# A change to a kernel

A Trainium2 kernel in Tile. Each change is traced through the code before it is run; then its result is given, and at the end why.

## The inputs

From the reference program:

~~~python
D_MODEL = 1024
BATCH = 1
SEQ = 128
DEPTH = 2
DEC_BATCH = 1
DEC_SEQ = 512
PAST_LEN = 128
GRID_W = 64
D_MIX = D_MODEL
LRU_W = D_MIX // 2
LRU_BLOCKS = 8
LRU_BW = LRU_W // LRU_BLOCKS
LRU_CONV = 4
LRU_C = 8.0
NA_HEADS = 4
NA_HD = 64
NA_W = NA_HEADS * NA_HD
NA_ROWS = 8
NA_COLS = 16
DF_HEADS = 4
DF_HD = 32
DF_VD = 2 * DF_HD
DF_QK_W = DF_HEADS * 2 * DF_HD
DF_V_W = DF_HEADS * DF_VD
D_IN = 2 * LRU_W + 3 * NA_W + 2 * DF_QK_W + DF_V_W
D_CAT = LRU_W + NA_W + DF_V_W
D_FF = 2816
FFN_CONV = 3
QBLOCK = 128
ROPE_BASE = 10000.0
EPS = 1e-6
NEG_INF = -1e30
N_MOD = 6
kernel_name = "hybrid_diffusion_prefix_trunk_step"
~~~

The reference program's inputs, by name, type and shape:

~~~text
x_prompt: float32 [1, 128, 1024]
x_sample: float32 [1, 512, 1024]
state_lru: float32 [1, 2, 2, 512]
cache_na_k: float32 [1, 2, 4, 128, 64]
cache_na_v: float32 [1, 2, 4, 128, 64]
cache_df_k: float32 [1, 2, 4, 2, 128, 32]
cache_df_v: float32 [1, 2, 4, 128, 64]
c: float32 [1, 1024]
c_ctx: float32 [1024]
ada_w: float32 [2, 1024, 6144]
ada_b: float32 [2, 6144]
norm_mix: float32 [2, 1024]
norm_ffn: float32 [2, 1024]
w_in: float32 [2, 1024, 2560]
lru_conv_w: float32 [2, 4, 512]
lru_conv_b: float32 [2, 512]
lru_wa: float32 [2, 2, 8, 64, 64]
lru_ba: float32 [2, 2, 512]
lru_wx: float32 [2, 2, 8, 64, 64]
lru_bx: float32 [2, 2, 512]
lru_lambda: float32 [2, 2, 512]
na_q_norm: float32 [2, 64]
na_k_norm: float32 [2, 64]
na_rpb: float32 [2, 4, 15, 31]
df_q_norm: float32 [2, 32]
df_k_norm: float32 [2, 32]
df_lambda: float32 [2, 4, 32]
df_subln: float32 [2, 64]
w_out: float32 [2, 1024, 1024]
ffn_up: float32 [2, 1024, 5632]
ffn_conv_w: float32 [2, 3, 5632]
ffn_conv_b: float32 [2, 5632]
ffn_down: float32 [2, 2816, 1024]
~~~

## The kernel

This version passes the check below. Parts that the changes do not touch are left out, as marked.

~~~python
import math
from contextlib import ExitStack
import numpy as np
import concourse.bass as bass
import concourse.tile as tile
from concourse import mybir
from concourse._compat import with_exitstack
F32 = mybir.dt.float32
FR = mybir.dt.float32r
I32 = mybir.dt.int32
AF = mybir.ActivationFunctionType
OP = mybir.AluOpType
AX = mybir.AxisListType
P = 128
D = 1024
KD = D // P
TP = 128
TS = 512
T = TP + TS
NT = T // P
HALF = ((0, 256), (256, 640))
SEG = ((0, 128, 1), (128, 640, 0))
HSEG = (((0, 128, 1), (128, 256, 0)), ((256, 640, 0),))
DEPTH = 2
D_IN = 2560
FF = 2816
EPS = 1e-6
NEG = -1e30
V_ADAB, V_NMIX, V_NFFN, V_CW, V_CB, V_BA, V_BX, V_LAM, V_ST = 0, 48, 56, 64, 80, 84, 92, 100, 108
V_SUB, V_GQ, V_GK, V_R1 = 116, 117, 118, 119
V_W0, V_W1, V_W2, V_FB, V_N = 119, 163, 207, 251, 295
C_ID, C_COS, C_SIN, C_MASK, C_N = 0, 128, 256, 384, 480
# ... lines 33 to 55 left out
def dram(ap, off, dims):
    return bass.AP(tensor=ap.tensor, offset=ap.offset + off, ap=[list(d) for d in dims])
@with_exitstack
def trunk_kernel(ctx: ExitStack, tc: tile.TileContext, A, O):
    nc = tc.nc
    PS = bass.MemoryType.PSUM
    const = ctx.enter_context(tc.tile_pool(name="const", bufs=1))
    tiny = ctx.enter_context(tc.tile_pool(name="tiny", bufs=4))
    gen = ctx.enter_context(tc.tile_pool(name="gen", bufs=8))
    rawp = ctx.enter_context(tc.tile_pool(name="rawp", bufs=2))
    ring = ctx.enter_context(tc.tile_pool(name="ring", bufs=4))
# ... lines 67 to 73 stand in the diff
    def g_tile(w=T, dt=F32, name="g"):
        t = gen.tile([P, T], dt, tag="g", name=name)
        return t if w == T else t[:, :w]
    def pT_tile(w):
# ... lines 78 to 85 stand in the diff
        return ps_s.tile([P, 512], F32, tag="s", name="s")
    def copy(eng, out, in_):
        if eng == "a":
            nc.scalar.activation(out, in_, AF.Copy)
        elif eng == "v":
            nc.vector.tensor_copy(out, in_)
        else:
            nc.gpsimd.tensor_copy(out, in_)
    def sub(out, a, b, eng=None):
        (eng or nc.vector).tensor_tensor(out, a, b, op=OP.subtract)
    def rsqrt(v, n, name="rs"):
        yi = tiny.tile([P, n], I32, tag=f"yi{n}", name=name, bufs=2)
        nc.vector.tensor_scalar(yi, v.bitcast(I32), -0.5, float(0x5F3759DF), op0=OP.mult, op1=OP.add)
        y = yi.bitcast(F32)
        w = tiny.tile([P, n], F32, tag=f"yw{n}", name=name + "w", bufs=2)
        for _ in range(3):
# ... lines 102 to 107 left out
    ident = cst[:, C_ID:C_ID + P]
    ones = const.tile([P, P], F32, name="ones")
    nc.vector.memset(ones, 1.0)
    vec = [const.tile([P, V_N], F32, name=f"vec{l}") for l in range(DEPTH)]
# ... lines 112 to 119 left out
    xt = xpool.tile([P, KD, T], F32, tag="xt", name="xt")
    xd = scratch.tile([DEPTH, P, KD, T], F32, name="xd")
    ssqt = const.tile([P, T], F32, name="ssq")
    ssq = [ssqt[:, lo:hi] for lo, hi in HALF]
    nstate = const.tile([P, DEPTH, 2, 4], F32, name="nstate")
    cin = g_tile(P, name="cin")
    nc.sync.dma_start(cin[0:8], dram(A["c"], 0, ((128, 8), (1, 128))))
    nc.sync.dma_start(cin[8:16], dram(A["c_ctx"], 0, ((128, 8), (1, 128))))
    h = [hpool.tile([P, KD, T], FR, tag=f"h{i}", name=f"pre{i}").bitcast(F32).rearrange("p k t -> p (k t)")
         for i in range(2)]
    xin = [h[0][:, t * D:t * D + D] for t in range(NT)]
# ... lines 131 to 159 stand in the diff
    def ada_group(l, g, ws=None):
        acc = ps_a.tile([P, 512], F32, tag="ada", name="ada")
        for k in range(KD):
            w = ws[k] if ws else ada_load(l, g, k, raw_tile("adaw"))
            for q in range(4):
                nc.tensor.matmul(acc[32 * q:32 * q + 32], cT[:, k], w[:, q * 512:q * 512 + 512],
                                 start=(k == 0), stop=(k == KD - 1))
# ... lines 167 to 173 stand in the diff
        for s in range(2):
            nc.vector.tensor_tensor(
                o[:, :, s].rearrange("p (g u) -> p u g", u=4),
                pt.rearrange("p (u g c) -> p u g c", u=4, g=4)[:, :, :, s],
                vec[l][:, V_ADAB + g * 16:V_ADAB + g * 16 + 16].rearrange("p (g u) -> p u g", u=4), op=OP.add)
        if g in (0, 2):
            w = 0 if g == 0 else 1
            sc = mod[l][:, 8:16] if g == 0 else mod[l][:, 32:40]
            gv = vec[l][:, V_NMIX:V_NMIX + 8] if g == 0 else vec[l][:, V_NFFN:V_NFFN + 8]
            for s in range(2):
                nc.vector.scalar_tensor_tensor(scl[l][:, w, :, s], sc[:, :, s], 1.0, gv, op0=OP.add, op1=OP.mult)
    def finish(gens):
        for g in gens:
# ... lines 187 to 193 stand in the diff
        for b in range(nb):
            nc.tensor.matmul(pt[:, b:b + 1], ssq[hf][:, b * P:b * P + P], ones[:, 0:1], start=True, stop=True)
# ... lines 196 to 202 stand in the diff
            nc.tensor.matmul(rbs[hf][:, b * P:b * P + P], ones, dg, start=True, stop=True)
    def norm_apply(xt, l, which, hf, h):
        lo, hi = HALF[hf]
        sh = 0 if which == 0 else 24
        for k in range(KD):
            x = g_tile(hi - lo, name="xn")
            rb = rbs[hf][:, :hi - lo]
            hk, lk = h[0][:, k, lo:hi], h[1][:, k, lo:hi]
            if hf == 0:
                nc.vector.tensor_tensor(x, xt[:, k, lo:hi], rb, op=OP.mult)
# ... lines 213 to 216 left out
                copy("va"[k % 2], hk, x)
# ... lines 218 to 220 left out
            nc.vector.scalar_tensor_tensor(x, xt[:, k, lo:hi], scl[l][:, which, k, 0:1], rb, op0=OP.mult, op1=OP.mult)
            if k % 4 == 2:
                nc.scalar.activation(x, x, AF.Identity, bias=bs)
                copy("a", hk, x)
                sub(lk, x, hk.bitcast(F32), nc.gpsimd)
            else:
# ... lines 227 to 233 stand in the diff
    nc.vector.memset(cT, 0.0)
    sg = tiny.tile([P, 16], F32, tag="sg", name="sg")
    nc.scalar.activation(sg, pt[:, :16], AF.Sigmoid)
# ... lines 237 to 266 stand in the diff
        ab, z, r, s = w
        nc.vector.scalar_tensor_tensor(ab, vl[l], -1.0, vl[l], op0=OP.mult, op1=OP.max)
        nc.scalar.activation(z, ab, AF.Exp, scale=-1.0)
        nc.vector.tensor_scalar(r, z, 2.0, None, op0=OP.add)
        nc.vector.reciprocal(r, r)
        nc.vector.tensor_tensor(z, z, r, op=OP.mult)
        nc.vector.tensor_tensor(r, z, z, op=OP.mult)
        nc.vector.tensor_scalar(s, r, 1.0 / 15, 1.0 / 13, op0=OP.mult, op1=OP.add)
        for k in (11, 9, 7, 5, 3, 1):
            nc.vector.tensor_tensor(s, s, r, op=OP.mult)
            nc.vector.tensor_scalar(s, s, 1.0 / k, None, op0=OP.add)
        nc.vector.tensor_tensor(s, s, z, op=OP.mult)
        nc.vector.tensor_scalar(ab, vl[l], -1.0, 0.0, op0=OP.mult, op1=OP.max)
        nc.vector.scalar_tensor_tensor(ab, s, 2.0, ab, op0=OP.mult, op1=OP.add)
        nc.vector.tensor_scalar(csp[:, 0, l * 8:l * 8 + 8], ab, 8.0, None, op0=OP.mult)
        nc.vector.tensor_scalar(csp[:, 1, l * 8:l * 8 + 8], ab, -8.0, None, op0=OP.mult)
# ... lines 283 to 290 left out
        nc.vector.reduce_sum(e, pr, axis=AX.X)
# ... lines 292 to 310 left out
    def unit(src, k, eng="a"):
        wh = ring.tile([P, 1024], FR, tag="wh", name="wh")
        wl = ring.tile([P, 1024], FR, tag="wl", name="wl")
        n = int(np.prod(src.shape[1:]))
        wh, wl = [w[:, :n].rearrange("p (k c) -> p k c", k=k) for w in (wh, wl)]
# ... lines 316 to 318 left out
    def wsplit(raw, nk, ncol, by_k=False, eng="a"):
        raw = raw[:, :nk * ncol].rearrange("p (k c) -> p k c", k=nk)
# ... lines 321 to 328 left out
    def weights(src, off, row, nk, ncol, by_k=False, eng="a"):
# ... lines 330 to 346 left out
    def load_x(l):
        xt = xpool.tile([P, KD, T], F32, tag="xt", name="xt")
# ... lines 349 to 351 left out
    def write_out(xt, hf):
        for t in range(HALF[hf][0] // P, HALF[hf][1] // P):
            row = raw_tile("yo")[:, :D]
            for q in range(2):
                pt = m_tile()
# ... lines 357 to 360 left out
            nc.sync.dma_start(dram(dst, max(t - 1, 0) * P * D, ((D, P), (1, D))), row)
    def h_tiles():
        return [hpool.tile([P, KD, T], FR, tag=f"h{i}", name=f"h{i}") for i in range(2)]
    def accumulate(xt, l, gate, m, hf, ps, stats):
        lo, hi = HALF[hf]
        for a, b, s in HSEG[hf]:
            nc.vector.scalar_tensor_tensor(xt[:, m, a:b], ps[:, a - lo:b - lo], mod[l][:, gate + m, s:s + 1],
                                           xt[:, m, a:b], op0=OP.mult, op1=OP.add)
        if stats:
            if m == 0:
                nc.scalar.activation(ssq[hf], xt[:, m, lo:hi], AF.Square)
            else:
# ... lines 373 to 384 stand in the diff
        w3 = raw.rearrange("p (k c) -> p k c", k=8)
        for v in range(2):
            nc.sync.dma_start(w3[:, :, v * P:v * P + P], dram(A["ffn_up"], l * D * 2 * FF + v * FF + i * P,
                                                            ((2 * FF, P), (P * 2 * FF, 8), (1, P))))
        return wsplit(raw, 8, 256)
    def mixer(xt, l, h, mix, ada, pre):
        lam_init = 0.8 - 0.6 * math.exp(-0.3 * l)
        win = l * D * D_IN
        wo = l * D * D
        units, raw3 = pre
        def big(name, dt=F32):
            return mix.tile([P, 2, T], dt, tag="big", name=name, bufs=8)
        def zb(name, dt=F32):
            return mix.tile([P, 2, T], dt, tag="zb", name=name, bufs=3)
        def z_tile(name):
            return mix.tile([P, 256], F32, tag="z", name=name, bufs=2)
# ... lines 401 to 408 left out
        gw = ring.tile([P, 1024], F32, tag="wh", name="gw")
        gw = gw.rearrange("p (k n j) -> p k n j", k=2, n=8)
        for kd, src in enumerate((A["lru_wa"], A["lru_wx"])):
# ... lines 412 to 414 left out
        def feat_half(st, hf, use):
            lo, hi = HALF[hf]
            ps = m_tile()[:, :hi - lo]
# ... lines 418 to 430 left out
        def lru_gates(j):
            lx = glg[j]
# ... lines 433 to 435 left out
            for t, sft in ((0, -1), (2, 1), (3, 2)):
                for a, b, _ in SEG:
                    oa, ob = max(a, a - sft), min(b, b - sft)
# ... lines 439 to 441 left out
            for dr in range(2):
                n = dr * 4 + j
                for kd, vb in ((0, V_BA), (1, V_BX)):
                    for lo, hi in HALF:
                        ps = s_tile()[:, :hi - lo]
# ... lines 447 to 494 left out
        for jp in range(2):
# ... lines 496 to 508 left out
        naset = xpool.tile([P, KD * T], F32, tag="xt", name="naset")
# ... lines 510 to 518 left out
        vp = naset[:, 2816:3072]
# ... lines 520 to 527 left out
        rp = g_tile(64, name="rp")
        nc.gpsimd.memset(rp[:60], 0.0)
        nc.sync.dma_start(rp[:60, 16:47], dram(A["na_rpb"], l * 1860, ((31, 60), (1, 31))))
        rps = rp[:60]
        nc.sync.dma_start(t2d, bass.AP(tensor=rps.tensor, offset=rps.offset, ap=[list(rps.ap[0]), [1, 16], [1, 48]]))
        def cache(src, nh, hd):
            return dram(A[src], l * 32768, ((hd, P), (P * hd, nh), (1, hd)))
        kcr = g_tile(256, name="kcr")
# ... lines 536 to 541 stand in the diff
                ps = m_tile()[:, :256]
                mm3(ps, [(cols(h, k, t * P, t * P + P), w(k, 0, 256)) for k in range(KD)])
                body(t, ps)
                if t == 0:
# ... lines 546 to 551 stand in the diff
            def body(t, ps):
                copy("a", z[:, t], ps)
# ... lines 554 to 560 stand in the diff
            nc.vector.tensor_tensor(zv, zv, r[:, :, None].to_broadcast([P, NT * nh, hd]), op=OP.mult)
            return z
        def transpose2(z):
            pt = t_tile()
            for f in range(2):
                nc.tensor.transpose(pt[:, f * P:f * P + P], z[:, f * P:f * P + P], ident)
            return pt[:, :256]
        copy("v", kc, heads(transpose2(kcr), 2))
        def out_cache(name, x, nh, hd):
            nc.sync.dma_start(dram(O[name], l * 32768, ((hd, P), (P * hd, nh), (1, hd))), heads(x, nh))
# ... lines 571 to 595 stand in the diff
                out_cache("nv", vp, 4, 64)
            else:
                v = z_tile("nv")
# ... lines 599 to 605 stand in the diff
                out_cache("dk", z[:, 0], 8, 32)
            tb = rope[l][w]
            zs = z[:, 1:]
            z2 = flat(zb("z2"))[:, :4 * 256].rearrange("p (t c) -> p t c", t=4)
            i6 = zs.rearrange("p t (h a e f) -> p t h a e f", h=8, a=2, e=2)
            o6 = z2.rearrange("p t (h a e f) -> p t h a e f", h=8, a=2, e=2)
            s5 = tb[:, 1].rearrange("p t (a e f) -> p t a e f", a=2, e=2)
            for a in range(2):
                for e in range(2):
                    nc.gpsimd.tensor_tensor(o6[:, :, :, a, e], i6[:, :, :, a, 1 - e],
                                            s5[:, :, None, a, e].to_broadcast([P, 4, 8, 8]), op=OP.mult)
            z4 = zs.rearrange("p t (h d) -> p t h d", h=8)
            nc.vector.tensor_tensor(z4, z4, tb[:, 0][:, :, None, :].to_broadcast([P, 4, 8, 32]), op=OP.mult)
            nc.vector.tensor_tensor(zs, zs, z2, op=OP.add)
            return z
        def stack(src, lead):
            st = g_tile(512, FR, name="st").rearrange("p (h w d) -> p h w d", h=4, w=4)
            hi, lo = (st[:, :, 0::3], st[:, :, 1:3]) if lead else (st[:, :, 0::2], st[:, :, 1::2])
            src = heads(src, 4)[:, :, None].to_broadcast([P, 4, 2, 32])
            copy("a", hi, src)
            sub(lo, src, hi.bitcast(F32))
            pt = t_tile()
            for hc in range(4):
                nc.tensor.transpose(pt[:, hc * P:hc * P + P], st[:, hc].rearrange("p w d -> p (w d)").bitcast(F32),
                                    ident)
            return heads(pt, 4)
# ... lines 632 to 638 stand in the diff
                kf = [big("ks", FR) for _ in range(2)]
                for t in range(NT):
# ... lines 641 to 646 stand in the diff
            copy("a", dv[:, t], ps)
            if t == 0:
                out_cache("dv", dv[:, 0], 4, 64)
        def transposed(p, nch):
            pT = pT_tile(nch * P)
            for c0 in range(0, nch, 4):
                n = min(4, nch - c0)
                pt = t_tile()
                for c in range(n):
                    nc.tensor.transpose(pt[:, c * P:c * P + P], p[:, (c0 + c) * P:(c0 + c + 1) * P], ident)
                copy("a", pT[:, c0 * P:(c0 + n) * P], pt[:, :n * P])
            return pT
        def normalised(p, src, nm, sm, scale=1.0):
            nc.scalar.activation(p, src, AF.Exp, bias=nm, scale=scale, accum_out=sm)
            nc.vector.reciprocal(sm, sm)
            nc.vector.tensor_scalar(p, p, sm, None, op0=OP.mult)
        def na_prompt():
            for f in range(2):
                o = t_tile()
                for i in range(2):
                    rows = slice(i * 64, i * 64 + 64)
                    s = s_tile()[:, :P]
                    nc.tensor.matmul(s, qp[rows, f], kt[rows, f, :P], start=True, stop=True)
                    nm, sm = small("nm"), small("sm")
                    nc.vector.reduce_max(nm, s, axis=AX.X, negate=True)
                    p = g_tile(P, name="p")
# ... lines 673 to 678 stand in the diff
                for cb in range(4):
                    ty = KTYPE[cb]
                    if cb != 2:
                        for i in range(2):
                            bl = bias[:, i, :256].rearrange("p (r c) -> p r c", r=8)
                            nc.sync.dma_start(bl, dram(t2d, (f * 2 + i) * 15 * 768 + (16, 8, 0)[ty],
                                                       ((48, P), (768, 8), (1, 32))))
                            mk = cst[:, C_MASK + ty * 32:C_MASK + ty * 32 + 32]
                            nc.gpsimd.tensor_tensor(bl, bl, mk[:, None, :].to_broadcast([P, 8, 32]), op=OP.add)
                    vg = vgs[cb % 2]
                    for ck in range(2):
                        nc.sync.dma_start(vg[:, ck], dram(nvd, (ck * 256 + KOFF[cb]) * 256 + f * P,
                                                          ((16384, 4), (256, 32), (1, P))))
                    o = t_tile()
                    pTs = []
                    for i in range(2):
                        rows = slice(i * 64, i * 64 + 64)
                        s = s_tile()[:, :384]
                        q = qb[rows, f, cb].rearrange("p r c -> p (r c)")
                        kl = kt[rows, f, TP:].rearrange("p (r c) -> p r c", r=8)[:, :, KOFF[cb]:KOFF[cb] + 32]
                        nc.tensor.matmul(s[:, :256], q, kl, start=True, stop=True)
                        nc.tensor.matmul(s[:, 256:], q, kc[rows, f], start=True, stop=True)
                        nm, sm = small("nm"), small("sm")
# ... lines 702 to 708 stand in the diff
                            vv = vg[:, ck, i * 64:i * 64 + 64] if ck < 2 else vc[:, c0:c0 + 64]
                            nc.tensor.matmul(o[i * 64:i * 64 + 64, :P], vv, pTs[i][:, ck * P:ck * P + P],
# ... lines 711 to 716 stand in the diff
            lg = zb("lg")
            for jj in range(2):
                for hf in range(2):
                    feat_half(lambda k: w(k, jj * P, jj * P + P), hf,
                              lambda lo, hi, ps: copy("a", lg[:, jj, lo:hi], ps))
                if jj == 0:
                    prep()
                next(ada, None)
            lgs.append(lg)
        for jp in range(2):
# ... lines 727 to 742 stand in the diff
                copy("a", kps, stack(dkp[:, c], True))
# ... lines 744 to 750 stand in the diff
                else:
                    pair = big("e") if hc == 2 else pair
                    e = pair[:, hc % 2, :nk * P]
                nm, sm = 3e38, small("sm")
                for u in range(nb):
                    s = s_tile()[:, :w]
                    kk = kps[:, hc] if b == 0 else ks[f][hc][:, u * w:u * w + w]
                    nc.tensor.matmul(s, qs[:, hc], kk, start=True, stop=True)
                    acc = small("nm")
                    nc.vector.tensor_scalar(e[:, u * w:u * w + w], s, -1.0, nm, op0=OP.mult, op1=OP.min,
                                            accum_out=acc)
# ... lines 762 to 768 stand in the diff
            pTs = []
            for i in range(2):
                (e0, s0), (e1, s1) = es[2 * i:2 * i + 2]
                nc.vector.reciprocal(r0[:, b, i:i + 1], s0)
                nc.vector.reciprocal(s1, s1)
                cf = small("cf")
# ... lines 775 to 793 stand in the diff
            nc.scalar.activation(sq, yt, AF.Square)
            v = tiny.tile([P, 10], F32, tag="yv", name="yv", bufs=2)
            nc.vector.reduce_sum(v, heads(sq, 10), axis=AX.X)
            nc.vector.tensor_scalar(v, v, 1.0 / 64, EPS, op0=OP.mult, op1=OP.add)
            rs = rsqrt(v, 10, "yr")
            nc.vector.tensor_scalar(rs, rs, 1.0 - lam_init, None, op0=OP.mult)
            nc.vector.tensor_tensor(heads(yt, 10), heads(yt, 10), rs[:, :, None].to_broadcast([P, 10, 64]), op=OP.mult)
        def df_cat(f):
            for b0, b1 in ((0, 4), (4, 5)):
                pt = t_tile()
                for b in range(b0, b1):
                    nc.tensor.transpose(pt[:, (b - b0) * P:(b - b0 + 1) * P], yts[f][:, b * P:b * P + P], ident)
                hi, lo = cols(catd, f, b0 * P, b1 * P)
                nc.scalar.activation(hi, pt[:, :(b1 - b0) * P], AF.Copy, scale=subln)
# ... lines 808 to 823 stand in the diff
            o = [x[:, 2 * jp:2 * jp + 2] for x in cat]
# ... lines 825 to 834 stand in the diff
        o = [x[:, 4:6] for x in cat]
        copy("a", o[0], yna)
        sub(o[1], yna, o[0].bitcast(F32))
        xt = load_x(l)
        for cg in range(4):
            w = take()
            for mm in range(2):
# ... lines 842 to 844 left out
                for hf, (lo, hi) in enumerate(HALF):
                    ps = m_tile()[:, :hi - lo]
                    mm3(ps, [(w(k, mm * P, mm * P + P), cols(cat, k, lo, hi)) for k in range(6)])
# ... lines 848 to 850 left out
        for hf, (lo, hi) in enumerate(HALF):
            for m in range(8):
                ps = m_tile()[:, :hi - lo]
                mm3(ps, [(w(k, m * P, m * P + P), cols(catd, k, lo, hi)) for k in range(2)])
                accumulate(xt, l, 16, m, hf, ps, True)
            if hf == 0:
                h = h_tiles()
            norm_half(xt, l, 1, hf, h)
            if hf == 0:
                prep()
        return xt, h, ready
# ... lines 862 to 868 stand in the diff
            return fp.tile([P, T], F32, tag="f", name=name, bufs=7)
        def up(i, ah, al, w, rs):
            us = []
            for v in range(2):
                r = rs[v] if rs else f_tile("raw")
# ... lines 874 to 877 left out
                nc.scalar.activation(u, r, AF.Identity, bias=vec[l][:, V_FB + m:V_FB + m + 1],
                                     scale=vec[l][:, V_W1 + m:V_W1 + m + 1])
                for vv, sft in ((V_W0, -1), (V_W2, 1)):
                    for a, b, _ in SEG:
                        oa, ob = max(a, a - sft), min(b, b - sft)
# ... lines 883 to 890 left out
        for p0, n in ((0, 8), (8, 8), (16, 6)):
            act = []
            for i in range(n):
                a = [fp.tile([P, T], FR, tag=f"act{w}", name=f"act{w}", bufs=8) for w in range(2)]
                if p0 + i == 0:
                    early = [[f_tile("raw") for v in range(2)] for _ in pre]
                    for w, rs in zip(pre, early):
                        for v in range(2):
                            up_half(w, v, rs[v], 0)
                if p0 + i < len(pre):
                    up(p0 + i, *a, pre[p0 + i], early[p0 + i])
                else:
                    up(p0 + i, *a, up_weights(l, p0 + i), None)
                act.append(a)
                next(ada, None)
            def down(k0, nk, cg, ncol):
# ... lines 907 to 913 stand in the diff
                for m in range(8):
                    w = down(0, 8, m // 2, 256) if m % 2 == 0 else w
                    for hf in range(2):
                        part(w, m % 2 * P, 0, 8, m, hf, False)
            else:
# ... lines 919 to 923 left out
                for hf in range(2):
                    for m in range(8):
                        part(w[m // 4], m % 4 * P, 2, 4, m, hf, not last)
                    if last:
                        write_out(xt, hf)
                    else:
# ... lines 930 to 953 stand in the diff
            h, pre = ffn(xt, l, h, fp, ada, last, pre)
    for l in range(DEPTH):
        for dr in range(2):
            nc.sync.dma_start(dram(O["st"], l * 1024 + dr * 512, ((1, P), (128, 4))), nstate[:, l, dr])
_INS = ["x_prompt", "x_sample", "state_lru", "cache_na_k", "cache_na_v", "cache_df_k", "cache_df_v", "c", "c_ctx",
        "ada_w", "ada_b", "norm_mix", "norm_ffn", "w_in", "lru_conv_w", "lru_conv_b", "lru_wa", "lru_ba", "lru_wx",
        "lru_bx", "lru_lambda", "na_q_norm", "na_k_norm", "na_rpb", "df_q_norm", "df_k_norm", "df_lambda", "df_subln",
        "w_out", "ffn_up", "ffn_conv_w", "ffn_conv_b", "ffn_down"]
# ... lines 962 to 980 left out
~~~

## The check

Each version is built for the chip and then run in the instruction-level simulator with its race detector on. The run must end, and the outputs must be finite and agree with the reference within bounds. A version can fail by a data race, a semaphore race, a deadlock, NaN or inf, wrong values, a read of memory that it has not written, or a refusal by the build. The simulator fills memory that was never written with NaN and refuses most reads of bytes that still belong to an earlier tile. Tile gives a tile its slot at its first write; tiles of one tag take their slots in the order in which the code first writes them, while other ready work may be reordered; a deadlock over slots is found when the kernel is built. The race detector takes semaphore waits and drains, with what follows from them, as order. Queue order serves between TensorE's matmuls and transposes, except in the row-tile case below; on another engine it does not order a compute instruction's write after an earlier compute instruction's read, whatever the distance. It also counts as data races, when nothing orders them, two engines on one PSUM bank and 32-partition quadrant, reads included; two matmuls from different row tiles of one tiling mode into one bank and quadrant; and two Pool instructions in which different Q7 cores both read or both write the same 16 partitions, the cores being counted from each operand's start partition. A wait on an engine's compute instruction covers its earlier compute instructions. Most reads of SBUF or PSUM bytes last written under another tensor's name are refused, padding included.

## Change 1, to the kernel above

~~~diff
--- before.py
+++ after.py
@@ -67,7 +67,8 @@
     hpool = ctx.enter_context(tc.tile_pool(name="hpool", bufs=1))
     xpool = ctx.enter_context(tc.tile_pool(name="xpool", bufs=1))
     scratch = ctx.enter_context(tc.tile_pool(name="scratch", bufs=1, space=bass.MemoryType.DRAM))
-    ps_m = ctx.enter_context(tc.tile_pool(name="ps_m", bufs=3, space=PS))
+    ps_m = ctx.enter_context(tc.tile_pool(name="ps_m", bufs=2, space=PS))
+    ps_o = ctx.enter_context(tc.tile_pool(name="ps_o", bufs=1, space=PS))
     ps_s = ctx.enter_context(tc.tile_pool(name="ps_s", bufs=2, space=PS))
     ps_t = ctx.enter_context(tc.tile_pool(name="ps_t", bufs=2, space=PS))
     ps_a = ctx.enter_context(tc.tile_pool(name="ps_a", bufs=1, space=PS))
@@ -78,8 +79,12 @@
         return gen.tile([P, T], F32, tag="pT", name="pT", bufs=2)[:, :w]
     def raw_tile(name="raw"):
         return rawp.tile([P, 2048], F32, tag="raw", name=name)
-    def m_tile():
-        return ps_m.tile([P, 512], F32, tag="m", name="m")
+    turn = [0]
+    def o_tile():
+        return ps_o.tile([P, 512], F32, tag="o", name="o")
+    def m_tile(every=False):
+        turn[0] += 1
+        return o_tile() if every and turn[0] % 3 == 0 else ps_m.tile([P, 512], F32, tag="m", name="m")
     def t_tile():
         return ps_t.tile([P, 512], F32, tag="t", name="t")
     def s_tile():
@@ -131,29 +136,35 @@
     for t in range(NT):
         src = A["x_prompt"] if t == 0 else A["x_sample"]
         nc.sync.dma_start(xin[t], dram(src, max(t - 1, 0) * P * D, ((D, P), (1, D))))
-    def load_vecs(l):
-        rows = [g_tile(P, name="vr") for _ in range(3)]
-        def put(r, at, src, off, n, dims=None):
-            nc.sync.dma_start(rows[r][at:at + n], dram(src, off, dims or ((128, n), (1, 128))))
-        put(0, V_ADAB, A["ada_b"], l * 6144, 48)
-        put(0, V_NMIX, A["norm_mix"], l * D, 8)
-        put(0, V_NFFN, A["norm_ffn"], l * D, 8)
-        put(0, V_CW, A["lru_conv_w"], l * 2048, 16)
-        put(0, V_CB, A["lru_conv_b"], l * 512, 4)
-        put(0, V_BA, A["lru_ba"], l * 1024, 8)
-        put(0, V_BX, A["lru_bx"], l * 1024, 8)
-        put(0, V_LAM, A["lru_lambda"], l * 1024, 8)
-        put(0, V_ST, A["state_lru"], l * 1024, 8)
-        for at, src, n in ((V_SUB, "df_subln", 64), (V_GQ, "na_q_norm", 64), (V_GK, "na_k_norm", 64)):
-            for h in range(2):
-                nc.sync.dma_start(rows[0][at:at + 1, h * 64:h * 64 + 64], dram(A[src], l * 64, ((64, 1), (1, 64))))
-        put(1, 0, A["ffn_conv_w"], l * 3 * 2 * FF, 88)
-        put(2, 0, A["ffn_conv_w"], l * 3 * 2 * FF + 88 * 128, 44)
-        put(2, 44, A["ffn_conv_b"], l * 2 * FF, 44)
-        for r, n, at in ((0, V_R1, 0), (1, 88, V_W0), (2, 88, V_W2)):
-            pt = t_tile()
-            nc.tensor.transpose(pt[:, :n], rows[r][:n, :], ident[:n, :n])
-            copy("v", vec[l][:, at:at + n], pt[:, :n])
+    def rows_in(l, groups, at0):
+        row = g_tile(P, name="vr")
+        top = 0
+        for at, src, off, n in groups:
+            if n > 0:
+                nc.sync.dma_start(row[at - at0:at - at0 + n], dram(A[src], off, ((128, n), (1, 128))))
+            else:
+                n = 1
+                for h in range(2):
+                    nc.sync.dma_start(row[at - at0:at - at0 + 1, h * 64:h * 64 + 64],
+                                      dram(A[src], off, ((64, 1), (1, 64))))
+            top = at - at0 + n
+        return row, top, at0
+    def rows_out(l, rows):
+        row, n, at = rows
+        pt = s_tile()
+        nc.tensor.transpose(pt[:, :n], row[:n, :], ident[:n, :n])
+        copy("v", vec[l][:, at:at + n], pt[:, :n])
+    def vecs_a(l):
+        return [rows_in(l, ((V_ADAB, "ada_b", l * 6144, 48), (V_NMIX, "norm_mix", l * D, 8),
+                            (V_NFFN, "norm_ffn", l * D, 8)), 0)]
+    def vecs_b(l):
+        return [rows_in(l, ((V_CW, "lru_conv_w", l * 2048, 16), (V_CB, "lru_conv_b", l * 512, 4),
+                            (V_BA, "lru_ba", l * 1024, 8), (V_BX, "lru_bx", l * 1024, 8),
+                            (V_LAM, "lru_lambda", l * 1024, 8), (V_ST, "state_lru", l * 1024, 8),
+                            (V_SUB, "df_subln", l * 64, 0), (V_GQ, "na_q_norm", l * 64, 0),
+                            (V_GK, "na_k_norm", l * 64, 0)), V_CW),
+                rows_in(l, ((V_W0, "ffn_conv_w", l * 6 * FF, 88),), V_W0),
+                rows_in(l, ((V_W2, "ffn_conv_w", l * 6 * FF + 88 * 128, 44), (V_FB, "ffn_conv_b", l * 2 * FF, 44)), V_W2)]
     def ada_load(l, g, k, w):
         nc.sync.dma_start(w, dram(A["ada_w"], (l * D + k * P) * 6144 + g * 2048, ((6144, P), (1, 2048))))
         return w
@@ -167,7 +178,7 @@
             yield
         row = g_tile(512, name="adar")
         copy("a", row, acc)
-        pt = t_tile()
+        pt = s_tile()
         for u in range(4):
             nc.tensor.transpose(pt[:, u * P:u * P + P], row[:, u * P:u * P + P], ident)
         o = mod[l][:, g * 16:g * 16 + 16, :]
@@ -187,7 +198,7 @@
             for _ in g:
                 pass
     rbs = [None, None]
-    def norm_stats(hf, alloc):
+    def norm_stats(hf):
         lo, hi = HALF[hf]
         nb = (hi - lo) // P
         pt = t_tile()
@@ -196,7 +207,7 @@
         v = tiny.tile([P, nb], F32, tag=f"nv{nb}", name="nv")
         nc.vector.tensor_scalar(v, pt[:, :nb], 1.0 / D, EPS, op0=OP.mult, op1=OP.add)
         r = rsqrt(v, nb, "nr")
-        rbs[hf] = alloc()
+        rbs[hf] = t_tile()
         for b in range(nb):
             dg = g_tile(P, name="dg")
             nc.vector.tensor_scalar(dg, ident, r[:, b:b + 1], None, op0=OP.mult)
@@ -227,7 +238,7 @@
                 nc.scalar.activation(hk, x, AF.Identity, bias=bs)
                 nc.vector.scalar_tensor_tensor(lk, x, bs, hk.bitcast(F32), op0=OP.add, op1=OP.subtract)
     def norm_half(xt, l, which, hf, h):
-        norm_stats(hf, t_tile)
+        norm_stats(hf)
         norm_apply(xt, l, which, hf, h)
     pt = t_tile()
     nc.tensor.transpose(pt[:, :16], cin[0:16, :], ident[:16, :16])
@@ -237,30 +248,41 @@
     nc.vector.tensor_tensor(cT[:, :, 0:2].rearrange("p k s -> p s k"),
                             sg.rearrange("p (s k) -> p s k", s=2),
                             pt[:, :16].rearrange("p (s k) -> p s k", s=2), op=OP.mult)
-    ws = []
-    for k in range(KD):
-        pre = h[1][:, k // 2 * 2048:k // 2 * 2048 + 2048] if k in (0, 2) else raw_tile("adaw")
-        ws.append(ada_load(0, 0, k, pre))
-        if k == 3:
-            load_vecs(0)
-    for t in range(NT):
-        tok = slice(t * P, t * P + P)
-        hf = 0 if t < 2 else 1
-        sst = ssq[hf][:, t * P - HALF[hf][0]:(t + 1) * P - HALF[hf][0]]
-        for q in range(2):
-            pt = m_tile()
-            for u in range(4):
-                nc.tensor.transpose(pt[:, u * P:u * P + P], xin[t][:, (q * 4 + u) * P:(q * 4 + u + 1) * P], ident)
-            copy("av"[q], xt[:, q * 4:q * 4 + 4, tok], pt.rearrange("p (u c) -> p u c", u=4))
-        for q in range(2):
-            s = g_tile(512, name="sq")
-            nc.scalar.activation(s.rearrange("p (u c) -> p u c", u=4), xt[:, q * 4:q * 4 + 4, tok], AF.Square)
-            a = sst if q == 0 else g_tile(P, name="sa")
-            nc.vector.reduce_sum(a, s.rearrange("p (u c) -> p c u", u=4), axis=AX.X)
-        nc.vector.tensor_tensor(sst, sst, a, op=OP.add)
-    for hf in range(2):
-        norm_stats(hf, m_tile)
-    finish([ada_group(0, 0, ws)])
+    def lx_load(l):
+        raws = []
+        for jp in range(2):
+            raw = raw_tile("lx").rearrange("p (k c) -> p k c", k=8)
+            nc.sync.dma_start(raw, dram(A["w_in"], l * D * D_IN + jp * 256, ((D_IN, P), (P * D_IN, 8), (1, 256))))
+            raws.append(raw)
+        return raws
+    early = vecs_a(0)
+    with tc.tile_pool(name="pro", bufs=1) as pro:
+        ws = [h[1][:, k * 2048:k * 2048 + 2048] for k in range(2)]
+        ws += [pro.tile([P, 2048], F32, name=f"pro{k}") for k in range(2, KD)]
+        for k in range(KD):
+            ada_load(0, 0, k, ws[k])
+        raws = lx_load(0)
+        late = vecs_b(0)
+        for r in early:
+            rows_out(0, r)
+        for t in range(NT):
+            tok = slice(t * P, t * P + P)
+            hf = 0 if t < 2 else 1
+            sst = ssq[hf][:, t * P - HALF[hf][0]:(t + 1) * P - HALF[hf][0]]
+            for q in range(2):
+                pt = (m_tile, s_tile)[q]()
+                for u in range(4):
+                    nc.tensor.transpose(pt[:, u * P:u * P + P], xin[t][:, (q * 4 + u) * P:(q * 4 + u + 1) * P], ident)
+                copy("av"[q], xt[:, q * 4:q * 4 + 4, tok], pt.rearrange("p (u c) -> p u c", u=4))
+            for q in range(2):
+                s = g_tile(512, name="sq")
+                nc.scalar.activation(s.rearrange("p (u c) -> p u c", u=4), xt[:, q * 4:q * 4 + 4, tok], AF.Square)
+                a = sst if q == 0 else g_tile(P, name="sa")
+                nc.vector.reduce_sum(a, s.rearrange("p (u c) -> p c u", u=4), axis=AX.X)
+            nc.vector.tensor_tensor(sst, sst, a, op=OP.add)
+        for hf in range(2):
+            norm_stats(hf)
+        finish([ada_group(0, 0, ws)])
     vl = [vec[l][:, V_LAM:V_LAM + 8] for l in range(DEPTH)]
     def lru_consts(l):
         w = [tiny.tile([P, 8], F32, tag=f"sp{i}", name=f"sp{i}", bufs=1) for i in range(4)]
@@ -373,12 +395,7 @@
                 q = g_tile(hi - lo, name="sq")
                 nc.scalar.activation(q, xt[:, m, lo:hi], AF.Square)
                 (nc.vector if m == 7 else nc.gpsimd).tensor_tensor(ssq[hf], ssq[hf], q, op=OP.add)
-    def lx_weights(l):
-        raws = []
-        for jp in range(2):
-            raw = raw_tile("lx").rearrange("p (k c) -> p k c", k=8)
-            nc.sync.dma_start(raw, dram(A["w_in"], l * D * D_IN + jp * 256, ((D_IN, P), (P * D_IN, 8), (1, 256))))
-            raws.append(raw)
+    def lx_units(raws):
         return [unit(raws[j // 2][:, :, j % 2 * P:j % 2 * P + P], 8, "v") for j in range(3)], raws[1][:, :, P:]
     def up_weights(l, i):
         raw = raw_tile("up")
@@ -536,6 +553,13 @@
         nc.sync.dma_start(heads(kcr, 4), cache("cache_na_k", 4, 64))
         nc.sync.dma_start(heads(vc, 4), cache("cache_na_v", 4, 64))
         nc.sync.dma_start(heads(dvc, 4), cache("cache_df_v", 4, 64))
+        def merge(*streams):
+            left = [[0, n, g] for g, n in streams]
+            while left:
+                s = min(left, key=lambda x: x[0] / x[1])
+                s[0] += 1
+                if next(s[2], left) is left:
+                    left = [x for x in left if x is not s]
         def tok_chunk(body):
             w = take()
             for t in range(NT):
@@ -546,6 +570,7 @@
                     prep()
                 if t % 2:
                     next(ada, None)
+                yield
         def normed_chunk(nh, hd):
             z = flat(zb("z")).rearrange("p (t c) -> p t c", t=NT)
             v = tiny.tile([P, NT * nh], F32, tag=f"v{nh}", name="v", bufs=2)
@@ -554,7 +579,7 @@
                 sq = z_tile("sq")
                 nc.scalar.activation(sq, ps, AF.Square)
                 nc.vector.reduce_sum(v[:, t * nh:t * nh + nh], heads(sq, nh), axis=AX.X)
-            tok_chunk(body)
+            yield from tok_chunk(body)
             nc.vector.tensor_scalar(v, v, 1.0 / hd, EPS, op0=OP.mult, op1=OP.add)
             r = rsqrt(v, NT * nh, "r")
             zv = z.rearrange("p t (h d) -> p (t h) d", h=nh)
@@ -571,25 +596,28 @@
         gq = vec[l][:, V_GQ:V_GQ + 1]
         gk = vec[l][:, V_GK:V_GK + 1]
         def na_q():
-            z = normed_chunk(4, 64)
+            z = yield from normed_chunk(4, 64)
             for t in range(NT):
                 pt = transpose2(z[:, t])
                 if t == 0:
                     nc.scalar.activation(qp, heads(pt, 2), AF.Copy, scale=gq)
+                    yield
                     continue
                 i = t - 1
                 for f in range(2):
                     o = qb[:, f, :, 6 - 2 * i:8 - 2 * i, :][:, :, ::-1, ::-1].rearrange("p b r c -> p r b c")
                     nc.scalar.activation(o, pt[:, f * P:f * P + P].rearrange("p (r b c) -> p r b c", r=2, b=4),
                                          AF.Copy, scale=gq)
+                yield
         def na_k():
-            z = normed_chunk(4, 64)
+            z = yield from normed_chunk(4, 64)
             ko = z_tile("ko")
             nc.vector.tensor_tensor(heads(ko, 4), heads(z[:, 0], 4), gna[:, l][:, None, :].to_broadcast([P, 4, 64]),
                                     op=OP.mult)
             out_cache("nk", ko, 4, 64)
             for t in range(NT):
                 nc.scalar.activation(kt[:, :, t * P:t * P + P], heads(transpose2(z[:, t]), 2), AF.Copy, scale=gk)
+                yield
         def na_v(t, ps):
             if t == 0:
                 copy("a", vp, ps)
@@ -599,7 +627,7 @@
                 copy("a", v, ps)
                 nc.sync.dma_start(nvd[(t - 1) * P:t * P, :], v)
         def df_qk(w):
-            z = normed_chunk(8, 32)
+            z = yield from normed_chunk(8, 32)
             z0 = heads(z[:, 0], 8)
             nc.vector.tensor_tensor(z0, z0, gdf[:, l, w][:, None, :].to_broadcast([P, 8, 32]), op=OP.mult)
             if w == 1:
@@ -632,7 +660,7 @@
         def df_k():
             dkr = g_tile(256, name="dkr")
             nc.sync.dma_start(heads(dkr, 8), cache("cache_df_k", 8, 32))
-            z = df_qk(1)
+            z = yield from df_qk(1)
             copy("v", dkp, z[:, 0])
             ks = []
             for f in range(2):
@@ -641,6 +669,7 @@
                     pt = stack((z[:, t + 1] if t < 4 else dkr)[:, f * P:f * P + P], True)
                     for i in range(2):
                         copy("av"[i], kf[i][:, :, t * P:t * P + P], pt[:, 2 * i:2 * i + 2])
+                    yield
                 ks.append([kf[hc // 2][:, hc % 2] for hc in range(4)])
             return ks
         def df_v(t, ps):
@@ -673,6 +702,7 @@
                     normalised(p, s, nm, sm)
                     nc.tensor.matmul(o[rows, :P], vp[:, f * P + i * 64:f * P + i * 64 + 64], transposed(p, 1),
                                      start=True, stop=True)
+                    yield
                 copy("a", yna[:, f, :P], o[:, :P])
         def na_sample():
             for f in range(2):
@@ -702,7 +732,9 @@
                         p = g_tile(384, name="p")
                         nc.vector.tensor_tensor_reduce(p, s, bias[:, i], -1.0, 3e38, OP.add, OP.min, nm)
                         normalised(p, p, nm, sm, -1.0)
+                        yield
                         pTs.append(transposed(p, 3))
+                        yield
                     for ck in range(3):
                         for i in range(2):
                             c0 = f * P + i * 64
@@ -711,6 +743,7 @@
                                              start=(ck == 0), stop=(ck == 2))
                     dst = yna[:, f, TP:].rearrange("p (r b c) -> p r b c", r=8, b=4)[:, :, cb][:, ::-1, ::-1]
                     copy("a", dst, o[:, :P].rearrange("p (r c) -> p r c", r=8))
+                    yield
         lgs = []
         for jp in range(2):
             w = take()
@@ -727,16 +760,20 @@
             act(lgs[jp], lgs[jp], AF.Gelu_apprx_tanh)
         for jp in range(2):
             nc.vector.tensor_tensor(glgs[jp], glgs[jp], lgs[jp], op=OP.mult)
-        ks = df_k()
-        zq = df_qk(0)
+        got = []
+        def keep(g):
+            got.append((yield from g))
+        for g in (df_k(), df_qk(0)):
+            finish([keep(g)])
+        ks, zq = got
         dv = flat(big("dv")).rearrange("p (t c) -> p t c", t=NT)
-        tok_chunk(df_v)
+        finish([tok_chunk(df_v)])
         subln = vec[l][:, V_SUB:V_SUB + 1]
         qs2 = flat(zb("qs", FR))
         qss = [heads(qs2[:, i * 512:i * 512 + 512], 4) for i in range(2)]
         yts = [ssqt]
         r0s = [tiny.tile([P, NT, 2], F32, tag="r0", name="r0", bufs=2) for f in range(2)]
-        def df_scores(f, b):
+        def df_scores(f, b, out):
             c = slice(f * P, f * P + P)
             if b == 0:
                 kps = heads(g_tile(512, FR, name="kp"), 4)
@@ -744,7 +781,6 @@
             qs = qss[(f * NT + b) % 2]
             copy("a", qs, stack(zq[:, b, c], False))
             nk, nb, w = (1, 1, P) if b == 0 else (5, 2, 320)
-            out = []
             for hc in range(4):
                 if hc < 2:
                     e = g_tile(nk * P, name="e")
@@ -762,7 +798,7 @@
                     nm = acc
                 nc.scalar.activation(e, e, AF.Exp, bias=nm, scale=-1.0, accum_out=sm)
                 out.append((e, sm))
-            return out
+                yield
         def df_values(f, b, es):
             nk = 1 if b == 0 else 5
             r0 = r0s[f]
@@ -775,19 +811,21 @@
                 nc.vector.scalar_tensor_tensor(cf, s0, nlam[:, l:l + 1], s1, op0=OP.mult, op1=OP.mult)
                 nc.vector.scalar_tensor_tensor(e0, e1, cf, e0, op0=OP.mult, op1=OP.add)
                 pTs.append(transposed(e0, nk))
-            o = m_tile()
+                yield
+            o = o_tile()
             for ck in range(nk):
                 for i in range(2):
                     c0 = f * P + i * 64
                     vv = dv[:, 0 if b == 0 else ck + 1, c0:c0 + 64] if ck < 4 else dvc[:, c0:c0 + 64]
                     nc.tensor.matmul(o[i * 64:i * 64 + 64, :P], vv,
                                      pTs[i][:, ck * P:ck * P + P], start=(ck == 0), stop=(ck == nk - 1))
-            ob = z_tile("ob")[:, :P]
+            ob = es[0][0][:, :P]
             copy("a", ob, o[:, :P])
             pt = t_tile()[:, :P]
             nc.tensor.transpose(pt, ob, ident)
             nc.vector.tensor_tensor(heads(yts[f][:, b * P:b * P + P], 2), heads(pt, 2),
                                     r0[:, b, :, None].to_broadcast([P, 2, 64]), op=OP.mult)
+            yield
         def df_norm(f):
             yt = yts[f]
             sq = g_tile(name="sq")
@@ -808,16 +846,21 @@
                 nc.vector.scalar_tensor_tensor(lo, pt[:, :(b1 - b0) * P], subln, hi.bitcast(F32), op0=OP.mult,
                                                op1=OP.subtract)
         def df_run(f):
-            es = df_scores(f, 0)
+            es = []
+            yield from df_scores(f, 0, es)
             for b in range(NT):
-                nxt = df_scores(f, b + 1) if b + 1 < NT else None
-                df_values(f, b, es)
+                nxt = []
+                sc = df_scores(f, b + 1, nxt) if b + 1 < NT else iter(())
+                for _ in df_values(f, b, es):
+                    for _ in range(2):
+                        yield next(sc, None)
                 es = nxt
             df_norm(f)
-        df_run(0)
-        na_q()
-        na_k()
-        tok_chunk(na_v)
+        def na_in():
+            yield from na_q()
+            yield from na_k()
+            yield from tok_chunk(na_v)
+        merge((df_run(0), 34), (na_in(), 25))
         finish([ada])
         cat = h_tiles()
         for jp in range(2):
@@ -825,10 +868,11 @@
             copy("a", o[0], glgs[jp])
             sub(o[1], glgs[jp], o[0].bitcast(F32))
         yna = big("yna")
-        na_prompt()
-        na_sample()
         yts.append(g_tile(name="yt"))
-        df_run(1)
+        def na():
+            yield from na_prompt()
+            yield from na_sample()
+        merge((na(), 44), (df_run(1), 50))
         catd = [big(f"catd{i}", FR) for i in range(2)]
         for f in range(2):
             df_cat(f)
@@ -862,7 +906,7 @@
     def ffn(xt, l, h, fp, ada, last, pre):
         def up_half(w, v, r, hf):
             lo, hi = HALF[hf]
-            ps = m_tile()[:, :hi - lo]
+            ps = m_tile(True)[:, :hi - lo]
             mm3(ps, [(w(k, v * P, v * P + P), cols(h, k, lo, hi)) for k in range(KD)])
             copy("a", r[:, lo:hi], ps)
         def f_tile(name):
@@ -907,7 +951,7 @@
                 return weights(A["ffn_down"], fd + (p0 + k0) * P * D + cg * ncol, D, nk, ncol)
             def part(w, c0, k0, nk, m, hf, stats):
                 lo, hi = HALF[hf]
-                ps = m_tile()[:, :hi - lo]
+                ps = m_tile(True)[:, :hi - lo]
                 mm3(ps, [(w(k, c0, c0 + P), [x[:, lo:hi] for x in act[k0 + k]]) for k in range(nk)])
                 accumulate(xt, l, 40, m, hf, ps, stats)
             if n == 8:
@@ -930,24 +974,27 @@
                         if hf == 0:
                             finish([ada])
                             hn = h_tiles()
-                            nxt = lx_weights(l + 1)
+                            nxt = lx_units(lx_load(l + 1))
                         norm_half(xt, l + 1, 0, hf, hn)
         return (None, None) if last else (hn, nxt)
     def chain(*gens):
         for g in gens:
             yield from g
-    lru_consts(0)
-    pre = lx_weights(0)
+    pre = lx_units(raws)
     h = h_tiles()
     for hf in range(2):
         norm_apply(xt, 0, 0, hf, h)
+    for r in late:
+        rows_out(0, r)
+    lru_consts(0)
     for l in range(DEPTH):
         last = l + 1 == DEPTH
         ada = chain(ada_group(l, 1), ada_group(l, 2))
         with tc.tile_pool(name="mix", bufs=1) as mix:
             xt, h, pre = mixer(xt, l, h, mix, ada, pre)
         if not last:
-            load_vecs(l + 1)
+            for r in vecs_a(l + 1) + vecs_b(l + 1):
+                rows_out(l + 1, r)
             lru_consts(l + 1)
         ada = iter(()) if last else ada_group(l + 1, 0)
         with tc.tile_pool(name="ffn", bufs=1) as fp:
~~~

### Trace

1. The hunks.
- `ps_m` drops from 3 banks to 2; new `ps_o` has 1.
- `o_tile`; `m_tile(True)` takes tag "o" on every third count.
- `load_vecs` splits into `rows_in` (tag "g") and `rows_out` (tag "s").
- `ada_group` transposes into "s".
- `norm_stats` puts `rbs` in "t".
- Prologue: pool `pro`, six [P,2048] tiles; `lx_load(0)` and `vecs_b(0)` issued early.
- `lx_units`, `merge`; chunk, attention and df functions become generators.
- `df_values`: `o` in "o", `ob` aliases `es[0][0]`.
- Two merges interleave df with na work; `yt` is declared earlier.
- `ffn` uses `m_tile(True)`; `rows_out(late)` and `lru_consts(0)` move after `norm_apply`.

2. PSUM space: 2+1+2+2+1 = 8 banks, as before. `pro` needs 48 KiB per partition and closes before `mix` opens; the SBUF total cannot be formed from the printed lines.

3. Vector rows. `vecs_a` has top 56+8 = 64, so columns 0:64. The first `vecs_b` group starts at 64 with top 118−64+1 = 55, so columns 64:119, with every row written, both 64-wide halves included. The other two cover 119:207 and 207:295. The offset `l*6*FF` equals `l*3*2*FF`. Transpose inputs start at partition 0.

4. Prologue "t" slots (2). `norm_stats(0)`: `pt` takes A and `rbs[0]` takes B. `norm_stats(1)`: `pt` retakes A after its read into `v`, and `rbs[1]` takes A after that. Both are held until `norm_apply`. Does anything between need "t"? `ada_group` and `rows_out` now use "s". The lines of `unit` are left out. Nothing printed blocks.

5. Prologue "g" slots (8). `late` holds 3 until `rows_out`, which needs only "s"; `sq`, `sa`, `dg`, `adar` and `xn` cycle in the other 5. `raws` hold both "raw" slots, and `ada_group(0,0,ws)` takes none. `ws[0:2]` are `h[1][:, 0:4096]` of 5120 columns. `norm_apply` reads `scl` and `mod`, built from columns 0:64, which `early` writes; its lines 213 to 216 and 218 to 220 are left out. `lru_consts(0)` follows `rows_out(late)`, so `V_LAM` is written first.

6. Generator exhaustion. `df_values` yields 3 times: after i=0, after i=1, and at the end. Each yield pulls 2 steps of `sc`. `df_scores` yields 4 times, so `nxt` holds 4 entries after 4 pulls, and pulls 5 and 6 return None. `df_run` yields 4+5·6 = 34, matching its weight. `na_in` yields 10+10+5 = 25. `na()` yields 4+8·5 = 44. The weight 50 for `df_run(1)` only sets the ratio. `yield next(sc, None)` yields None, never `left`, so `merge` runs each stream to the end.

7. `ob = es[0][0][:, :P]` is the `e0` of i=0. Its last read is `transposed(e0, nk)`, and Tile orders the copy after that read within the tile. For b=0 the width is exactly P. `qss` parity: scores b+1 write the other buffer, and all score matmuls of b precede values b.

8. First merge, slots. `z` of `na_q` ("zb", 3 slots) lives beside `zq` and `qs2`: exactly 3. The `z` of `na_k` waits for the `z` of `na_q`, whose readers all come earlier in code. "t" tiles in `na_q`, `stack` and `transposed` are consumed before each yield. "pT" is used only by df here. "big" (8): two `glgs`, four `kf`, `dv` and one `pair` make 8. Can `pair` for b+1 get a slot? It is written at hc=2, pulled after i=1 of values b has read `e0` and `e1` of the old pair, so the old pair releases. Part of the rest of "big" use sits in lines left out.

9. Second merge: the "pT" tag has `bufs=2`, and both streams now use it. In `na_sample`, `pTs[0]` is written at the second step of each cb, `pTs[1]` at the fourth, and both are read only at the fifth: `matmul(o[...], vv, pTs[i][...])`. In `df_values`, `pTs[0]` is written before the first yield, `pTs[1]` before the second, and both are read in the third segment. Each stream therefore needs both slots at once.

10. Merge order by hand. Step a of na runs at key (a−1)/44 and step d of df at (d−1)/50; ties go to na. The order is na1, df1, df2, na2, df3, na3, df4, na4, df5, na5, df6, na6, df7, na7, df8, na8, df9, df10, na9.
- na1 to na4 are `na_prompt` steps that write a pT and read it at once.
- df5 writes D0 (values b=0, i=0); df7 writes D1; df9 reads both.
- na5 is the softmax of i=0; na6 writes N0; na8 writes N1; na9 reads both.
- Checks: df5 has key 0.08, between na4 (0.068) and na5 (0.091). na6 has 0.114 and df7 0.12. na8 has 0.159, df9 0.16 and na9 0.182.

11. First-write order in tag "pT": D0, N0, D1, N1. D0 and N0 take the two slots. D1 needs one of them released.
- D0 is released after its readers. For b=0, nk=1: the i=0 matmul reads D0 only, writing `o[0:64]` in `o_tile`. It does not depend on D1 by data, and ready work may be reordered, so D0 can release and D1 takes its slot. The i=1 matmul then releases D1, and N1 takes that slot.
- The same holds for nk=5. The i=0 and i=1 chains write disjoint partitions of `o`, but in one bank. If Tile orders same-tile writes in code order (ck0 i0, ck0 i1, ck1 i0), D0's release needs D1. Two TensorE writes get queue order only, which is an ordering between them.

12. A middle trip under that ordering. Values b=1: D0' at df11 (0.20), D1' at df13 (0.24), reads at df15 (0.28). For cb=1: N0' at na11 (0.227), N1' at na13 (0.273), reads at na14 (0.295). The order is D0', N0', D1', N1'. D0' and N0' hold both slots. The reads alternate i inside `for ck`, so D0's ck=1 matmul follows D1's ck=0 matmul in the same bank, and N0's likewise follows N1's. If that order is kept, neither slot frees. If disjoint partitions carry no edge, step 13 applies.

13. "t" slots in the same window. The `o = t_tile()` of cb=1 gets its slot at first write, at na14 in code, after the `pt` tiles of D1' and N1' in tag order. N0's readers need `o`, and in tag order `o` must follow the `pt` of N1'. D1' uses two `pt` tiles (4+1 chunks), and both wait for D1's pT slot. The `pt` of N1' then has no "t" slot, so N0' is stuck. Only the D0' chain in `ps_o` can free a slot, and only if all five i=0 matmuls may pass the i=1 matmuls that sit between them. The pattern recurs over the following trips: D0 df17 (0.32), N0 na16 (0.341), D1 df19 (0.36), N1 na18 (0.386).

14. The reverse nesting, which does not rest on that freedom. For cb=3: N0 na21 (0.455), N1 na23 (0.50), reads na24 (0.523). For b=3: D0 df23 (0.44), D1 df25 (0.48), the same shape again. For cb=4: N0 na26 (0.568), N1 na28 (0.614), reads na29 (0.636). For b=4: D0 df29 (0.56), D1 df31 (0.60), the same shape once more. No reverse case arises, so the cycle depends on the order kept between the i chains in `o`.

15. `ffn`: "o" is free after the mixer, and each `ps` is consumed by `copy` or `accumulate` at once.

16. Weighing. The prologue, indices and first merge close. In the second merge, four pT tiles overlap on two slots in the four trips with nk=5. The only escape needs five accumulating matmuls to be lifted over interleaved writes to the same PSUM tile and bank, where TensorE writes are kept in queue order. The likelier result is a slot cycle found at build, ahead of any run-time fault. SBUF overflow from `pro` is possible but cannot be shown from the printed lines. The forecast is a deadlock on tag "pT".

Verdict before the run: it deadlocks (chance of passing: 22 in 100).

### Result

The version deadlocked.

~~~text
DeadlockException: Deadlock detected!
Tile xt_3945 (needed by I-3946, InstDMACopy from kernel.py::372) is waiting for a slot of tag 'xt' (without tag= or offset=, a tile's tag is its name) of pool 'xpool' (bufs=1); all of that tag's slots are held by naset_1006.
Tile m_3999 (needed by I-4000, InstMatmult from kernel.py::363) is waiting for a slot of tag 'm' (without tag= or offset=, a tile's tag is its name) of pool 'ps_m' (bufs=2); all of that tag's slots are held by m_3948, m_3969.
Tile wh_4083 (needed by I-4085, InstActivation from kernel.py::94) is waiting for a slot of tag 'wh' (without tag= or offset=, a tile's tag is its name) of pool 'ring' (bufs=4); all of that tag's slots are held by wh_2806, wh_2810, wh_3991, wh_3995.
Tile w_4265 (needed by I-4266, InstDMACopy from kernel.py::353) is waiting for a slot of tag 'raw' of pool 'rawp' (bufs=2); all of that tag's slots are held by w_4081, w_4173.
Tile pT_3324 (needed by I-3330, InstActivation from kernel.py::94) is waiting for a slot of tag 'pT' (without tag= or offset=, a tile's tag is its name) of pool 'gen' (bufs=2); all of that tag's slots are held by pT_3255, pT_3313.
Tile t_3366 (needed by I-3367, InstMatmult from kernel.py::685) is waiting for a slot of tag 't' (without tag= or offset=, a tile's tag is its name) of pool 'ps_t' (bufs=2); all of that tag's slots are held by t_3325, t_3331.
If the tiles on a line above must be live at the same time, raise bufs= for their tag or give some of them another tag.
  line 1024, in kernel: with tile.TileContext(nc) as tc:
~~~

## Trying a fix

Steps 9, 12 and 13 found it: `pT_3255` and `pT_3313` hold both slots, `pT_3324` waits with `t_3325` and `t_3331` held, and `t_3366` waits behind them. `df_values` must spend each pT before its `yield`; doing so there keeps `o` in `ps_o`, off tag "t".

~~~diff
--- before.py
+++ after.py
@@ -803,5 +803,5 @@
             nk = 1 if b == 0 else 5
             r0 = r0s[f]
-            pTs = []
+            o = o_tile()
             for i in range(2):
                 (e0, s0), (e1, s1) = es[2 * i:2 * i + 2]
@@ -811,13 +811,11 @@
                 nc.vector.scalar_tensor_tensor(cf, s0, nlam[:, l:l + 1], s1, op0=OP.mult, op1=OP.mult)
                 nc.vector.scalar_tensor_tensor(e0, e1, cf, e0, op0=OP.mult, op1=OP.add)
-                pTs.append(transposed(e0, nk))
-                yield
-            o = o_tile()
-            for ck in range(nk):
-                for i in range(2):
-                    c0 = f * P + i * 64
+                pT = transposed(e0, nk)
+                c0 = f * P + i * 64
+                for ck in range(nk):
                     vv = dv[:, 0 if b == 0 else ck + 1, c0:c0 + 64] if ck < 4 else dvc[:, c0:c0 + 64]
                     nc.tensor.matmul(o[i * 64:i * 64 + 64, :P], vv,
-                                     pTs[i][:, ck * P:ck * P + P], start=(ck == 0), stop=(ck == nk - 1))
+                                     pT[:, ck * P:ck * P + P], start=(ck == 0), stop=(ck == nk - 1))
+                yield
             ob = es[0][0][:, :P]
             copy("a", ob, o[:, :P])
~~~

A df pT now dies within its step. No df pT step falls between an N1 write and its reads, so at most one N slot is held then and two slots suffice. `o` lives across yields, but `ps_o` has no other user in the mixer, and the two chains write different quadrants. Tag "g" beside the attention tiles rests partly on left-out lines, and a race hidden by the deadlock remains possible. Passing is more likely than not. Chance of passing: 70 in 100.

The patched version passed the check.

The run confirms the cause: both merges stay, and two pT slots suffice once `df_values` spends each pT in its own step. It was not run on a chip. The patch cures the fault, giving up the alternation of the two `i` chains inside `ck`. "must spend" is too strong: `na_sample` could likely spend its own pT at once, holding a "t" slot for `o` longer; no run tested that.

## Why change 1 failed

By the check, a tag's slots go out in the order of first writes, and by the message a tile waits while every slot of its tag is held. Interleaved users need slots for all the tiles that must be live together. In the original kernel `na_prompt()`, `na_sample()` and `df_run(1)` ran one after the other, so a pair from one stream never met a pair from the other.

On a chip. The build stops while the instructions are being ordered, so no program exists and nothing reaches a chip.

The trace in hindsight. Steps 9, 12 and 13 decided it; step 13 also predicted the two held "t" tiles.

Step 14's "cb=4" is false: `cb` runs 0 to 3, and that trip is f=1, cb=0. Its keys are right. Step 16's "five accumulating matmuls to be lifted" is false: four, ck=1 to 4, since ck=0 of i=0 already comes first. Step 13's "all five i=0 matmuls may pass" has the same miscount.

The failing run settles the doubt of steps 11 to 14: the i=0 chain did not pass the i=1 matmuls. The patched version, which finishes the i=0 chain before the i=1 tile is made, passed.

Steps 4, 5 and 8 rested partly on left-out lines; step 16 rested on a guess about the order kept between matmuls.

To carry over. When a change interleaves two streams that share a pool tag, write out the merged first-write order and count the tiles each stream must hold together. Two streams that each need a pair can split two slots between them and block.
